# Pool-engine ordering in a raw-semaphore masked-softmax matmul: waits between GpSimd fills, and the fill counter that the output DMAs wait on

A Trainium2 kernel in Tile, reviewed for correctness before it was run.

## The reference

~~~python
import numpy as np
def setup_inputs():
    batch, m, k, n = 16, 512, 512, 512
    return {
        "x": np.random.randn(batch, m, k).astype(np.float32),
        "weight": np.random.randn(k, n).astype(np.float32),
        "scale": np.float32(0.125),
        "mask": (np.triu(np.ones((m, n))) == 0).astype(np.float32),
    }
def reference(x: np.ndarray, weight: np.ndarray, scale: float,
              mask: np.ndarray) -> np.ndarray:
    y = scale * np.matmul(x, weight)
    y = np.where(mask == 1, y, -1e9)
    y_max = np.max(y, axis=-1, keepdims=True)
    y_exp = np.exp(y - y_max)
    return (y_exp / np.sum(y_exp, axis=-1, keepdims=True)).astype(np.float32)
import numpy as _np_drawn
_drawn = setup_inputs
def setup_inputs():
    _np_drawn.random.seed(199779177)
    return _drawn()
~~~

## The kernel before

This version failed with a data race:

~~~text
RaceCondition: Serialization hazard (Pool instruction with Q7 core 4 writing SBUF partitions 64-79 then Pool instruction with Q7 core 0 writing SBUF partitions 64-79): the earlier instruction is Pool instruction #7 and engine Pool is only synchronized with Pool instructions through #5 when the current instruction issues; two Q7 cores both reading, or both writing, the same 16 SBUF partitions at the same time can corrupt data and hang the Pool engine (seen on trn2 hardware). Make the Pool engine wait for the earlier instruction's completion before it issues the current one.
Earlier instruction:
I-764 :  PL TensorScalarAffineSelect out=[dt.bfloat16@ident_bf_set:[[128, 128], [1, 128]]] in=[R[Pool_val_1065353216_765], dt.bfloat16@ident_bf_set:[[128, 128], [1, 128]]] base=0 pattern=[[-1, 128]] channel_multiplier=1 compare_op=AluOpType.not_equal fill_value=nan  update:S[s_ident]++1
Current instruction:
I-768 :  PL Memset out=[dt.bfloat16@band_set+131072:[[2048, 64], [256, 8], [1, 128]]] mode=Const constant=0  update:S[s_gfill]++1
~~~

~~~python
from contextlib import ExitStack
import concourse.bass as bass
import concourse.tile as tile
from concourse import bass_utils, mybir
from concourse.masks import make_identity
from concourse._compat import with_exitstack
FP32 = mybir.dt.float32
BF16 = mybir.dt.bfloat16
AF = mybir.ActivationFunctionType
ALU = mybir.AluOpType
MASK_NEG = -512.0
P = 128
X_BUFS = 8
OUT_BUFS = 8
WARM = 12
@with_exitstack
def kernel_body(
    ctx: ExitStack,
    tc: tile.TileContext,
    x: bass.AP,
    weight: bass.AP,
    scale: float,
    mask: bass.AP,
    out: bass.AP,
):
    nc = tc.nc
    B, M, K = x.shape
    K2, N = weight.shape
    assert K == K2 and N == 512 and K == 512 and M == 512 and B % 2 == 0
    KT = K // P
    T = 4
    HP = P // 2
    HB = 2 * P
    U = B
    PE = mybir.EngineType.PE
    x_r = x.rearrange("(c e) (h p t) k -> c h p e (t k)", e=2, h=2, t=T)
    out_r = out.rearrange("(c e) (h p t) n -> c h p e (t n)", e=2, h=2, t=T)
    diag_r = bass.AP(tensor=mask.tensor, offset=mask.offset, ap=[[N, P], [P * N + P, KT], [1, P]])
    ctx.enter_context(tc.tile_critical(no_gpsimd_drain=True))
    ctx.enter_context(nc.cleanup_on_exit())
    def sbuf(name, shape, dtype):
        return ctx.enter_context(nc.sbuf_tensor(name, shape, dtype))[:]
    def psum(name, shape, dtype):
        return ctx.enter_context(nc.psum_tensor(name, shape, dtype))[:]
    ident_bf = sbuf("ident_bf", [P, P], BF16)
    w_f32 = sbuf("w_f32", [P, KT, N], FP32)
    w_bf = sbuf("w_bf", [P, KT, N], BF16)
    diag_f32 = sbuf("diag_f32", [P, KT, P], FP32)
    diag_bf = sbuf("diag_bf", [P, KT, P], BF16)
    spread = sbuf("spread", [P, T, P], BF16)
    zeros = sbuf("zeros", [P, N], BF16)
    band = sbuf("band", [P, 2, T, HB], BF16)
    ots = [sbuf(f"ot{i}", [P, T, N], FP32) for i in range(OUT_BUFS)]
    xfs = [sbuf(f"xf{i}", [P, T, K], FP32) for i in range(X_BUFS)]
    xbs = [sbuf(f"xb{i}", [P, T, K], BF16) for i in range(2)]
    xts = [sbuf(f"xt{i}", [P, KT, T, P], BF16) for i in range(2)]
    rsums = [sbuf(f"rsum{i}", [P, T], FP32) for i in range(4)]
    rinvs = [sbuf(f"rinv{i}", [P, T], FP32) for i in range(4)]
    pts = [[psum(f"pt{i}{j}", [P, 2, T, P], BF16) for j in range(2)] for i in range(2)]
    pys = [psum(f"py{t}", [P, N], FP32) for t in range(T)]
    def sem(name):
        return nc.alloc_semaphore(name)
    s_x = [sem(f"s_x{i}") for i in range(X_BUFS)]
    s_o = [sem(f"s_o{i}") for i in range(OUT_BUFS)]
    s_mask, s_w = sem("s_mask"), sem("s_w")
    s_zero, s_fill, s_gfill = sem("s_zero"), sem("s_fill"), sem("s_gfill")
    s_ident, s_spread, s_diag = sem("s_ident"), sem("s_spread"), sem("s_diag")
    s_pm = sem("s_pm")
    s_band, s_wv, s_wa = sem("s_band"), sem("s_wv"), sem("s_wa")
    s_cast = [sem(f"s_cast{i}") for i in range(2)]
    s_ev = [sem(f"s_ev{i}") for i in range(2)]
    s_ea = [sem(f"s_ea{i}") for i in range(2)]
    s_pt = [sem(f"s_pt{i}") for i in range(2)]
    s_py = sem("s_py")
    s_exp = [[sem(f"s_exp{i}{t}") for t in range(T)] for i in range(2)]
    s_norm, s_row = sem("s_norm"), sem("s_row")
    def nth(u):
        return u // 2 + 1
    def sync_program(sync):
        def load(u):
            b = u % X_BUFS
            sync.dma_start(xfs[b].rearrange("p t k -> p (t k)"), x_r[u // 2, u % 2]).then_inc(s_x[b], 16)
        load(0)
        sync.dma_start(diag_f32, diag_r).then_inc(s_mask, 16)
        sync.dma_start(w_f32, weight.rearrange("(p kt) n -> p kt n", kt=KT)).then_inc(s_w, 16)
        for u in range(1, X_BUFS):
            load(u)
        sync.wait_ge(s_gfill, 3)
        for u in range(U):
            b = u % OUT_BUFS
            sync.wait_ge(s_norm, u + 1)
            if u % 2 == 0:
                sync.wait_ge(s_row, u // 2 + 1)
            sync.dma_start(out_r[u // 2, u % 2], ots[b].rearrange("p t n -> p (t n)")).then_inc(s_o[b], 16)
            if u + X_BUFS < U:
                sync.wait_ge(s_cast[u % 2], nth(u))
                load(u + X_BUFS)
        for u in range(U - OUT_BUFS, U):
            sync.wait_ge(s_o[u % OUT_BUFS], 16 * (u // OUT_BUFS + 1))
    def tensor_program(tensor):
        tensor.wait_ge(s_zero, 1)
        for _ in range(WARM):
            tensor.matmul(pys[0], lhsT=zeros[:, :P], rhs=zeros, start=True, stop=True)
        def transpose(i):
            xb = xbs[i]
            for kt in range(KT):
                for t in range(T):
                    last = tensor.transpose(
                        pts[i][kt // 2][:, kt % 2, t],
                        xb[:, t].rearrange("p (k kt) -> p kt k", kt=KT)[:, kt],
                        ident_bf,
                    )
                if kt % 2:
                    last.then_inc(s_pt[kt // 2], 1)
        def multiply(h, n):
            NC = (h + 1) * HB
            tensor.wait_ge(s_ev[h], n)
            tensor.wait_ge(s_ea[h], n)
            for t in range(T):
                tensor.wait_ge(s_exp[1 - h][t], n)
                for kt in range(KT):
                    tensor.matmul(
                        pys[t][:, :NC],
                        lhsT=xts[h][:, kt, t],
                        rhs=w_bf[:, kt, :NC],
                        start=(kt == 0),
                        stop=(kt == KT - 1),
                    )
                tensor.matmul(
                    pys[t][:, h * HB : NC],
                    lhsT=ident_bf,
                    rhs=band[:, h, t],
                    start=False,
                    stop=True,
                    skip_group_check=True,
                ).then_inc(s_py, 1)
        tensor.wait_ge(s_ident, 1)
        tensor.wait_ge(s_cast[0], 1)
        transpose(0)
        tensor.wait_ge(s_spread, 4)
        tensor.wait_ge(s_diag, 1)
        for t in range(T):
            tensor.matmul(
                pys[t], lhsT=spread[:, t], rhs=diag_bf.rearrange("k b c -> k (b c)"), start=True, stop=True
            ).then_inc(s_pm, 1)
        tensor.wait_ge(s_gfill, 2)
        tensor.wait_ge(s_band, T)
        tensor.wait_ge(s_wv, 1)
        tensor.wait_ge(s_wa, 1)
        with tensor.Fori(1, U // 2) as n:
            tensor.wait_ge(s_cast[1], n)
            transpose(1)
            multiply(0, n)
            tensor.wait_ge(s_cast[0], n + 1)
            transpose(0)
            multiply(1, n)
        n = U // 2
        tensor.wait_ge(s_cast[1], n)
        transpose(1)
        multiply(0, n)
        multiply(1, n)
    def vector_program(vector):
        vector.memset(zeros, 0.0).then_inc(s_zero, 1)
        for i in range(0, OUT_BUFS, 2):
            vector.memset(ots[i][:, :, HB:], 0.0).then_inc(s_fill, 1)
        def cast(u):
            b = u % X_BUFS
            vector.wait_ge(s_x[b], 16 * (u // X_BUFS + 1))
            if u >= 2:
                vector.wait_ge(s_pt[1], u - 1)
            vector.tensor_copy(xbs[u % 2], xfs[b]).then_inc(s_cast[u % 2], 1)
        def evict(u):
            vector.wait_ge(s_pt[0], u + 1)
            if u >= 2:
                vector.wait_ge(s_py, T * (u - 1))
            vector.tensor_copy(xts[u % 2][:, 0:2], pts[u % 2][0]).then_inc(s_ev[u % 2], 1)
        def normalise(u):
            ot = ots[u % OUT_BUFS]
            NC = (u % 2 + 1) * HB
            r = rinvs[u % 4]
            vector.wait_ge(s_exp[u % 2][T - 1], nth(u) + u % 2)
            vector.reciprocal(r, rsums[u % 4])
            for t in range(T):
                last = vector.tensor_scalar_mul(ot[:, t, :NC], ot[:, t, :NC], r[:, t : t + 1])
            last.then_inc(s_norm, 1)
        cast(0)
        vector.wait_ge(s_mask, 16)
        vector.tensor_scalar(
            out=diag_bf,
            in0=diag_f32,
            scalar1=-MASK_NEG,
            scalar2=MASK_NEG,
            op0=ALU.mult,
            op1=ALU.add,
        ).then_inc(s_diag, 1)
        evict(0)
        for t in range(T):
            vector.wait_ge(s_pm, t + 1)
            src = pys[t].rearrange("p (h g c) -> p h g c", h=2, g=2)
            vector.tensor_copy(band[:HP, :, t, :P], src[:HP, :, 0]).then_inc(s_band, 1)
        vector.wait_ge(s_w, 16)
        vector.tensor_copy(w_bf[:, 0:2], w_f32[:, 0:2]).then_inc(s_wv, 1)
        cast(1)
        for u in range(U + 1):
            if u + 2 < U:
                cast(u + 2)
            if u + 1 < U:
                evict(u + 1)
            if u >= 1:
                normalise(u - 1)
    def scalar_program(scalar):
        scalar.wait_ge(s_ident, 1)
        for g in range(2):
            for e in range(2):
                scalar.copy(
                    spread.rearrange("k t (g p e) -> k t g p e", g=2, e=2)[:, :, g, :, e],
                    ident_bf.rearrange("k (p t) -> k t p", t=T),
                ).then_inc(s_spread, 1)
        def evict(u):
            scalar.wait_ge(s_pt[1], u + 1)
            if u >= 2:
                scalar.wait_ge(s_py, T * (u - 1))
            scalar.copy(xts[u % 2][:, 2:4], pts[u % 2][1]).then_inc(s_ea[u % 2], 1)
        def exponentiate(u):
            h = u % 2
            b = u % OUT_BUFS
            NC = (h + 1) * HB
            if u >= OUT_BUFS:
                scalar.wait_ge(s_o[b], 16 * (u // OUT_BUFS))
            if u >= 4:
                scalar.wait_ge(s_norm, u - 3)
            for t in range(T):
                scalar.wait_ge(s_py, T * u + t + 1)
                scalar.activation(
                    out=ots[b][:, t, :NC],
                    in_=pys[t][:, :NC],
                    func=AF.Exp,
                    bias=0.0,
                    scale=float(scale),
                    accum_out=rsums[u % 4][:, t : t + 1],
                ).then_inc(s_exp[h][t], 1)
        evict(0)
        for t in range(T):
            scalar.wait_ge(s_pm, t + 1)
            src = pys[t].rearrange("p (h g c) -> p h g c", h=2, g=2)
            scalar.copy(band[HP:, :, t, P:], src[HP:, :, 1]).then_inc(s_exp[1][t], 1)
        scalar.wait_ge(s_w, 16)
        scalar.copy(w_bf[:, 2:4], w_f32[:, 2:4]).then_inc(s_wa, 1)
        for u in range(U):
            if u + 1 < U:
                evict(u + 1)
            exponentiate(u)
    def gpsimd_program(gpsimd):
        gpsimd.memset(ident_bf, 0.0).then_inc(s_ident_raw, 1)
        gpsimd.wait_ge(s_ident_raw, 1)
        gpsimd.affine_select(
            out=ident_bf,
            in_=ident_bf,
            compare_op=ALU.not_equal,
            fill=1.0,
            base=0,
            pattern=[[-1, P]],
            channel_multiplier=1,
        ).then_inc(s_ident, 1)
        gpsimd.memset(band[:HP, :, :, P:], MASK_NEG).then_inc(s_gfill, 1)
        gpsimd.memset(band[HP:, :, :, :P], 0.0).then_inc(s_gfill, 1)
        gpsimd.wait_ge(s_fill, OUT_BUFS // 2)
        for i in range(0, OUT_BUFS, 2):
            last = gpsimd.memset(ots[i][0:2, 0, HB:], 1.0 / N)
        last.then_inc(s_gfill, 1)
        for u in range(0, U, 2):
            gpsimd.wait_ge(s_norm, u + 1)
            gpsimd.memset(ots[u % OUT_BUFS][0:2, 0, :HB], 1.0 / N).then_inc(s_row, 1)
    s_ident_raw = sem("s_ident_raw")
    with nc.Block(no_gpsimd_drain=True) as block:
        block.sync(sync_program)
        block.tensor(tensor_program)
        block.vector(vector_program)
        block.scalar(scalar_program)
        block.gpsimd(gpsimd_program)
_INS = ['x', 'weight', 'scale', 'mask']
_OUTS = [((16, 512, 512), 'float32')]
_NUMBERS = {'scale': 0.125}
def kernel(**inputs):
    import numpy as _np
    import concourse.bacc as _bacc
    import concourse.tile as _tile
    from concourse import mybir as _mybir
    from concourse.bass_utils import run_bass_kernel_spmd as _run
    nc = _bacc.Bacc("TRN2", target_bir_lowering=False, num_devices=1)
    arrays, args = {}, []
    for name in _INS:
        if name in _NUMBERS:
            args.append(_NUMBERS[name])
            continue
        a = _np.ascontiguousarray(inputs[name])
        if a.dtype.kind in "iu":
            a = a.astype(_np.int64)
        arrays[f"in_{name}_dram"] = a
        args.append(nc.dram_tensor(f"in_{name}_dram", a.shape, _mybir.dt.from_np(a.dtype), kind="ExternalInput").ap())
    for i, (shape, dtype) in enumerate(_OUTS):
        dt = _mybir.dt.from_np(_np.dtype(dtype))
        args.append(nc.dram_tensor(f"out_{i}_dram", shape, dt, kind="ExternalOutput").ap())
    with _tile.TileContext(nc) as tc:
        kernel_body(tc, *args)
    r = _run(nc, [arrays], core_ids=[0])
    got = tuple(r.results[0][f"out_{i}_dram"] for i in range(len(_OUTS)))
    return got[0]
~~~

## The change

The kernel computes softmax(scale · x @ weight) under a strictly lower-triangular mask. It runs sixteen half-batch units through PE transposes, bf16 matmuls, a mask band added on the PE, Exp on ScalarE and normalisation on VectorE. This version orders every GpSimd fill behind the completion of the one before it, so that no two Q7 cores work on the same partitions at once. Each even output buffer's fill now has its own `s_gfill` increment, and the output queue waits for all six.

~~~diff
--- before.py
+++ after.py
@@ -84,9 +84,9 @@
         sync.dma_start(diag_f32, diag_r).then_inc(s_mask, 16)
         sync.dma_start(w_f32, weight.rearrange("(p kt) n -> p kt n", kt=KT)).then_inc(s_w, 16)
         for u in range(1, X_BUFS):
             load(u)
-        sync.wait_ge(s_gfill, 3)
+        sync.wait_ge(s_gfill, 2 + OUT_BUFS // 2)
         for u in range(U):
             b = u % OUT_BUFS
             sync.wait_ge(s_norm, u + 1)
             if u % 2 == 0:
@@ -261,16 +261,21 @@
             base=0,
             pattern=[[-1, P]],
             channel_multiplier=1,
         ).then_inc(s_ident, 1)
+        gpsimd.wait_ge(s_ident, 1)
         gpsimd.memset(band[:HP, :, :, P:], MASK_NEG).then_inc(s_gfill, 1)
+        gpsimd.wait_ge(s_gfill, 1)
         gpsimd.memset(band[HP:, :, :, :P], 0.0).then_inc(s_gfill, 1)
-        gpsimd.wait_ge(s_fill, OUT_BUFS // 2)
-        for i in range(0, OUT_BUFS, 2):
-            last = gpsimd.memset(ots[i][0:2, 0, HB:], 1.0 / N)
-        last.then_inc(s_gfill, 1)
+        for j, i in enumerate(range(0, OUT_BUFS, 2)):
+            gpsimd.wait_ge(s_fill, j + 1)
+            gpsimd.wait_ge(s_gfill, 2 + j)
+            gpsimd.memset(ots[i][0:2, 0, HB:], 1.0 / N).then_inc(s_gfill, 1)
+        gpsimd.wait_ge(s_gfill, 2 + OUT_BUFS // 2)
         for u in range(0, U, 2):
             gpsimd.wait_ge(s_norm, u + 1)
+            if u:
+                gpsimd.wait_ge(s_row, u // 2)
             gpsimd.memset(ots[u % OUT_BUFS][0:2, 0, :HB], 1.0 / N).then_inc(s_row, 1)
     s_ident_raw = sem("s_ident_raw")
     with nc.Block(no_gpsimd_drain=True) as block:
         block.sync(sync_program)
~~~

## The check

The check is the build for the chip, then a run in the instruction-level simulator with its race detector on. The run must end, and the outputs must be finite and agree with the reference within bounds. The ways it can end:

A. it passes
B. a data race: two accesses to the same memory (SBUF, PSUM or DRAM) that nothing orders, a PSUM bank conflict among them
C. a semaphore race: a wait that different increments can meet, or an increment or clear that is not ordered with a wait and can change what the wait sees
D. deadlock or hang: instructions wait on each other for ever, whether the build finds the cycle, the simulator stops, or the run times out
E. NaN or inf turns up in an output or on the way
F. wrong values: finite, but they differ from the reference by more than the check allows
G. a read of memory that was never written or still holds another tile's data, or an access out of bounds
H. the build refuses the kernel: no space, an operand or instruction that the hardware rules do not allow, or a check of the builder such as low-precision accumulation
I. the chip stops the program with an error

## The review, before the run

**Pool chain (the changed code).**
- The order is now ident memset, wait `s_ident_raw`, `affine_select`, wait `s_ident`, first band memset, wait `s_gfill` 1, second band memset (`s_gfill` = 2).
- The four `ots` fills wait `s_gfill` 2, 3, 4, 5 and raise it to 6. `2 + OUT_BUFS // 2` is 6 in both sync and gpsimd.
- The reported pair, `affine_select` against `band[HP:]`, is closed by `gpsimd.wait_ge(s_ident, 1)`.
- `s_fill` reaches 4 from VectorE's four opening memsets, which wait on nothing, so `wait_ge(s_fill, j + 1)` is always met.
- The row loop waits `s_row` at `u // 2`, which is the previous trip's increment. There is no self-deadlock.
- PE's `wait_ge(s_gfill, 2)` still means both band halves are filled, because every increment comes from Pool in a waited order.

**Load and store buffers.**
- `load(u + 8)` follows `s_cast[u % 2] >= u // 2 + 1`, so `xfs` is free. `s_x` waits are 16, then 32.
- `exponentiate(u)` for u ≥ 8 waits `s_o[b] >= 16`. That store waited `s_norm`, and `s_row` for even u.

**Transposes.** `transpose(0)` for unit 2n follows `multiply(0, n)`, which waited `s_ev[0]` and `s_ea[0]` at n, so `pts[0]` has been evicted. `pts[1]` is symmetric. `xts` reuse waits `s_py >= 4(u-1)`.

**`pys` banks.**
- `s_exp[1][t]` starts at 1 from the band copy, so `multiply(0, n)` waiting n means unit 2n-3 has been read. `multiply(1, n)` waits for unit 2n-2.
- `normalise` adds `u % 2` to account for the extra count.
- There are eight banks: four `pts` and four `pys`, 2 KiB each.
- In the band copies VectorE reads partitions 0–63 and ScalarE 64–127 of one bank. These are different quadrants, which the Trainium skill's PSUM page allows.

**Loop.** Fori covers n = 1..7 and the epilogue does n = 8, so units 0..15 are all transposed and multiplied. No cyclic wait was found.

**Values.**
- Partition 2p+e holds row 4p+t, and `spread` picks mask row k = 4p+t. Band quarters are written by Pool, VectorE, Pool and ScalarE with no gap.
- The mask adds 0.125 · -512 = -64, and exp(-64) is negligible. Unmasked logits stay near ±15, so omitting the max is safe.
- Row 0 is overwritten with 1/512, and columns 256+ of even buffers are zeroed once.
- bf16 operands give about 0.0066 rms logit error.

**Same-engine order on VectorE (least trusted).** In `normalise`, `vector.reciprocal(r, rsums[u % 4])` writes `rinvs[u % 4]`. The very next instruction, `vector.tensor_scalar_mul(ot[:, t, :NC], ot[:, t, :NC], r[:, t : t + 1])` with t = 0, reads it as a per-partition scalar.
- The reciprocal carries no `then_inc`, and VectorE waits on nothing between the two. The last VectorE wait is on `s_exp`, before the reciprocal. Only the last multiply signals, through `s_norm`.
- The Trainium skill's VectorE page says the drain after a DVE op does not make such a read safe. It measured a `[P,1]` result used as the next op's scalar operand as stale in every trial.
- The old report counts what Pool is "synchronized with" among its own instructions, so program order alone is not taken as completion there.
- The ident memset and `affine_select` also run on one engine over the same bytes, and they already have a semaphore between them. The reciprocal has none.
- The earlier run stopped on Pool's first few instructions, so it says nothing about this pair, which first executes after unit 0's Exp.
- The reverse hazard on `rinvs` is closed, because `exponentiate(u)` waits `s_norm >= u - 3`.

The remaining doubt is whether the detector applies this rule to VectorE. If it does not, nothing else found here would stop the kernel.

A 0.34, B 0.58, C 0.02, D 0.02, E 0.01, F 0.01, G 0.01, H 0.01, I 0.00

Forecast: B

## The result

The version failed with a data race.

~~~text
RaceCondition: Single-core race (core 0)
READ(rinv0) without proper synchronization with prior op WRITE(rinv0) which is DVE instruction #19, but this READ is only synchronized with DVE instructions through #15.
Prior Instruction I-379 : DVE Reciprocal wait:S[s_exp03]>=1 out=[dt.float32@rinv0_set:[[4, 128], [1, 4]]] in=[dt.float32@rsum0_set:[[4, 128], [1, 4]]] 
Current Instruction I-380 : DVE TensorScalarPtr out=[dt.float32@ot0_set:[[2048, 128], [1, 256]]] in=[dt.float32@ot0_set:[[2048, 128], [1, 256]], dt.float32@rinv0_set:[[4, 128], [1, 1]]] op0=AluOpType.mult reverse0=False op1=AluOpType.bypass reverse1=False apply_transpose=False is_tensor_scalar_addr=False is_scalar_tensor_tensor=False is_tensor_tensor_scan=False negate_second_output=False 
~~~

## The repair

A later version passed the same check. Against the failing version:

~~~diff
--- before.py
+++ after.py
@@ -73,7 +73,7 @@
     s_pt = [sem(f"s_pt{i}") for i in range(2)]
     s_py = sem("s_py")
     s_exp = [[sem(f"s_exp{i}{t}") for t in range(T)] for i in range(2)]
-    s_norm, s_row = sem("s_norm"), sem("s_row")
+    s_inv, s_norm, s_row = sem("s_inv"), sem("s_norm"), sem("s_row")
     def nth(u):
         return u // 2 + 1
     def sync_program(sync):
@@ -179,7 +179,8 @@
             NC = (u % 2 + 1) * HB
             r = rinvs[u % 4]
             vector.wait_ge(s_exp[u % 2][T - 1], nth(u) + u % 2)
-            vector.reciprocal(r, rsums[u % 4])
+            vector.reciprocal(r, rsums[u % 4]).then_inc(s_inv, 1)
+            vector.wait_ge(s_inv, u + 1)
             for t in range(T):
                 last = vector.tensor_scalar_mul(ot[:, t, :NC], ot[:, t, :NC], r[:, t : t + 1])
             last.then_inc(s_norm, 1)
~~~

## Which parts matter

Each of these was run through the same check:

- only the part of the repair at lines 76 to 76 (from `s_norm, s_row = sem("s_norm"), sem("s_row")`) of the failing version: failed with a data race, as before

## Why

The fault is in `normalise`, in code the change did not touch. `vector.reciprocal(r, rsums[u % 4])` writes `rinvs[u % 4]`. The next VectorE instruction is the t = 0 trip of `vector.tensor_scalar_mul(ot[:, t, :NC], ot[:, t, :NC], r[:, t : t + 1])`, which reads column 0 of that buffer as a per-partition scalar. The reciprocal raises no semaphore and VectorE waits on nothing between the two, so only program order separates the write from the read.

The numbers in the message can be counted out, starting at 1.

- `zeros` is #1 and the four `ots` fills are #2–#5.
- `cast(0)` is #6, the `diag_bf` op is #7 and `evict(0)` is #8.
- The four band copies are #9–#12, the `w_bf` copy is #13 and `cast(1)` is #14.
- At u = 0 the main loop adds `cast(2)` as #15 and `evict(1)` as #16.
- At u = 1 it adds `cast(3)` as #17 and `evict(2)` as #18. `normalise(0)` then opens with its reciprocal as #19.

The printed `wait:S[s_exp03]>=1` agrees, since `nth(0) + 0` is 1.

"Through #15" follows from waits VectorE made for other reasons. `evict(2)` waits for `s_pt[0]` to reach 3. PE raises it to 3 only in the `transpose(0)` that follows `tensor.wait_ge(s_cast[0], n + 1)` with n = 1. The second increment of `s_cast[0]` is `cast(2)`, which is #15. No later wait brings proof that #16 to #19 have completed. #19 has no increment at all, so no wait placed between it and the read could prove it complete.

The previous version contained the same pair. Its run stopped at the Pool report, so it could not show this one. In this run unit 0's Exp has finished. That needs PE past `tensor.wait_ge(s_gfill, 2)`, so the Pool chain up to the second band memset ran without a report. The failing run alone does not settle the later Pool fills. The passing version keeps them unchanged.

The repair attaches `.then_inc(s_inv, 1)` to the reciprocal and adds `vector.wait_ge(s_inv, u + 1)` before the multiplies. `normalise` runs once per u, in order, with one increment each. The count is therefore u before the call, and only this unit's reciprocal can bring it to u + 1. The four multiplies start after the reciprocal has completed. This is a cure: it adds the missing dependency rather than hiding the pair from the checker.

Line 76 only allocates `s_inv`. Run alone, it failed with the same class of race, so the increment and the wait do the work, and the declaration is there so that they can name the semaphore. Neither of those two lines was run alone. By the code, the increment without the wait orders nothing, and the wait without the increment would never be met (not run).

The repair changes nothing else, so no other code of the failing version needed changing to pass this check.

## On a chip

Harm on a chip is likely. The Trainium skill's VectorE page measured on trn2 that a `[P,1]` result used as the very next DVE op's scalar operand, with no semaphore, was read stale in every trial. That measurement used `tensor_reduce`, not a reciprocal. If the same holds here, the t = 0 rows would be scaled by whatever `rinvs[u % 4]` held before, which is the reciprocal of unit u - 4 or nothing written yet. The same page says one intervening DVE op removes the effect, so t = 1 to 3 would probably be spared. No chip run is shown.

## The review in hindsight

The review forecast B and named the exact pair that the tool reported. The deciding step was to look inside `normalise` for a signal between two consecutive VectorE instructions: "The reciprocal carries no `then_inc`, and VectorE waits on nothing between the two." It also saw that the earlier run had stopped too soon to say anything about this pair, so unchanged code was not treated as tested code.

It kept 0.34 on a pass because it was unsure that the detector applies the rule to VectorE. The old report could only suggest that by analogy with Pool, so the doubt was fair.

One check was left out. The reciprocal reads all four columns of `rsums[u % 4]`, written by four ScalarE activations, yet VectorE waits only on `s_exp[u % 2][T - 1]`. The review did not ask whether that one wait covers t = 0 to 2. It did no damage: the tool reported nothing on `rsum0`, and the repaired version passed with the same wait.

## What to carry to other kernels

When a change fixes the one race a tool reported, read on past the point where that run stopped: code after it has not been tested by the run. In kernels with hand-placed semaphores, look for consecutive instructions on one engine where the second reads what the first wrote, above all a `[P,1]` statistic used as a scalar operand. Give the producer an increment and the consumer a wait for a count that cannot be reached without that producer. Between two compute instructions off the PE, program order and the automatic drain after a DVE op do not stand in for completion.
